# A change to a kernel

A Trainium2 kernel in raw Bass. Each change is traced through the code before it is run; then its result is given, and at the end why.

## The inputs

From the reference program:

~~~python
D_MODEL = 1024
BATCH = 1
SEQ = 256
DEPTH = 4
CHUNK = 64
N_MIXERS = 3
NORM_EPS = 1e-6
N_SUBLAYER_NORMS = 6
HG_EXPAND = 128
HG_HEADS = D_MODEL // HG_EXPAND
HG_F_DIM = HG_HEADS * HG_EXPAND
HG_V_DIM = D_MODEL // HG_HEADS
HG_BLOCK = 16
HG_MID = HG_BLOCK // 2
DA_HEAD_DIM = 64
DA_HEADS = D_MODEL // (2 * DA_HEAD_DIM)
DA_Q_BLOCK = 128
POOL_WINDOWS = (2, 4, 8, 16)
POOL_GROUPS = len(POOL_WINDOWS)
POOL_GROUP_DIM = D_MODEL // POOL_GROUPS
D_FF = 2816
N_A = (DEPTH + 2) // 3
N_B = (DEPTH + 1) // 3
N_C = DEPTH // 3
DEPTH_2 = 2
N_HYB = (DEPTH_2 + 1) // 2
N_REC = DEPTH_2 // 2
CONV_K = 4
D_SSM = D_MODEL
SSM_HEAD_DIM = 64
SSM_HEADS = D_SSM // SSM_HEAD_DIM
SSM_GROUPS = 2
SSM_STATE = 128
SSM_CONV_DIM = D_SSM + 2 * SSM_GROUPS * SSM_STATE
SSD_CHUNK = 128
FOX_HEAD_DIM = 128
FOX_HEADS = 8
D_FOX = FOX_HEADS * FOX_HEAD_DIM
Q_BLOCK = 128
HYB_IN = D_SSM + SSM_CONV_DIM + SSM_HEADS + 3 * D_FOX + FOX_HEADS
D_RNN = D_MODEL
RNN_BLOCKS = 8
RG_LRU_C = 8.0
def setup_inputs(seed=0):
    out = dict(first_inputs(seed))
    for name, value in second_inputs(seed + 1).items():
        if name != "x":
            out[name + "_2"] = value
    return out
def setup_inputs(seed=0):
    import zlib
    import numpy as np
    out = dict(_drawn_inputs(seed))
    spreads = {}
    factors = {'ssm_conv_b_2': 5.172,
     'ssm_d_2': 2.833,
     'ssm_norm_g_2': 10.138,
     'rec_b_a_2': 46.761,
     'rec_b_x_2': 21.878,
     'fox_b_f_2': 2.829}
    for name, (base, spread) in spreads.items():
        noise = np.random.default_rng([zlib.crc32(name.encode()), seed]).standard_normal(out[name].shape)
        drawn = base * np.exp(spread * noise) if base else spread * noise
        out[name] = __import__('jax').numpy.asarray(drawn.astype(out[name].dtype))
    for name, factor in factors.items():
        out[name] = (out[name] * factor).astype(out[name].dtype)
    return out
~~~

## The kernel

This version passes the check below. Parts that the changes do not touch are left out, as marked.

~~~python
import math
from contextlib import ExitStack
import numpy as np
import concourse.bass as bass
import concourse.mybir as mybir
from concourse.alu_op_type import AluOpType as ALU
F32 = mybir.dt.float32
F32R = mybir.dt.float32r
I32 = mybir.dt.int32
ACT = mybir.ActivationFunctionType
AX_X = mybir.AxisListType.X
P = 128
T = 256
TT = T // P
D = 1024
# ... lines 16 to 36 left out
FFN, HGRN, DIFF, POOL, HYB, REC = "ffn", "hgrn", "diff", "pool", "hyb", "rec"
# ... lines 38 to 44 left out
def build(nc, a, out):
    def ffn(n, gain):
        return dict(kind=FFN, gain=gain, segs=[
# ... lines 48 to 51 left out
    for l in range(4):
        g = VEC_GAIN1 + 6 * l
        subs.append(ffn(2 * l, g))
        if l % 3 == 0:
            j = l // 3
            subs.append(dict(kind=HGRN, gain=g + 2, layer=l, j=j, segs=[
                Segment(f"hgrn_in_{j}", 4 * D // PC, tokens=(4, 6, 9, 11)), out_proj(f"hgrn_out_{j}")]))
        elif l == 1:
            subs.append(dict(kind=DIFF, gain=g + 2, layer=l, segs=[Segment("diff_in", 3 * D // PC), out_proj("diff_out")]))
        else:
            subs.append(dict(kind=POOL, gain=g + 2, segs=[
                Segment("pool_in", D // PC), Segment("pool_group", 1, reads=0, whole=True), out_proj("pool_out")]))
        subs.append(ffn(2 * l + 1, g + 4))
    for l in range(2):
        g = VEC_GAIN2 + 6 * l
        subs.append(ffn(8 + 2 * l, g))
        if l == 0:
            subs.append(dict(kind=HYB, gain=g + 2, segs=[
                Segment("hyb_small_zx", 1 + (D + 1536) // PC), Segment("hyb_qkv", 3 * D // PC, first_half=1),
                Segment("hyb_out", 8, wide=4)]))
        else:
            subs.append(dict(kind=REC, gain=g + 2, segs=[
# ... lines 74 to 79 left out
    for n, s in enumerate(subs):
        s["n"], s["fill"] = n, fills
        fills += 1
        s["ls0"], s["it"], s["xw"] = log1ps, hgrns, token_mixers
# ... lines 84 to 100 left out
    with ctx:
# ... lines 102 to 113 left out
        xs = sb("xs", [P, KD, 2 * T], F32R)
# ... lines 115 to 128 left out
        MB = 10
# ... lines 130 to 143 left out
        mix = sb("mix", [P, MB, KD, T])
        hs = nc.alloc_sbuf_tensor_at("hs", [P, KF, 2 * T], F32R, offset=mix_offset)
        sq = mix[:, MB - 1]
        upd = mix[:, MB - 2]
        pp = ctx.enter_context(nc.psum_tensor("pp", [P, 4, 2 * T], F32))
        pm = ctx.enter_context(nc.psum_tensor("pm", [P, 4, 2 * T], F32))
# ... lines 150 to 181 left out
        def act_rec(act, s, read_out, split, rstd):
# ... lines 183 to 189 left out
            def hook(p):
                if p == 0:
                    act.wait_ge(sem("log1p_negabs"), s["ls0"] + 1)
                    nc.scalar.activation(rec_col[:, 0, :], rec_col[:, 0, :], ACT.Exp).then_inc(sem("log1p_exp"), 1)
                    return
                first_tap(p - 1)
                if p == 1:
                    act.wait_ge(sem("log1p_w"), s["ls0"] + 1)
                    nc.scalar.activation(rec_col[:, 3, :], rec_col[:, 1, :], ACT.Ln).then_inc(sem("log1p_ln"), 1)
                    for k in range(KD):
                        e = nc.scalar.activation(R_IN[:, k, :], h[:, k, :], ACT.Copy, scale=vec[:, k, s["gain"]:s["gain"] + 1])
                    e.then_inc(sem("rec_in"), 1)
            read_out(xseg, s, after_first=lambda: rstd(rpre[:, :], 2 * s["n"]), hook=hook)
# ... lines 203 to 243 left out
            def hook(p):
                if p == 0:
                    return
                if p == 1:
                    dve.wait_ge(sem("log1p_exp"), s["ls0"] + 1)
                    log1p_quotient(dve, *(rec_col[:, r, :] for r in range(3)))
                if p >= 2:
                    conv(p - 2)
                if p == 2:
                    dve.wait_ge(sem("log1p_ln"), s["ls0"] + 1)
                    v.tensor_tensor(rec_col[:, 3, :], rec_col[:, 3, :], rec_col[:, 2, :], ALU.add)
                    dve.drain()
                    v.scalar_tensor_tensor(rec_col[:, 4, :], rec_col[:, 5, :], 0.0, rec_col[:, 3, :], ALU.min, ALU.subtract)
                    dve.drain()
                    v.tensor_scalar(rec_col[:, 4, :], rec_col[:, 4, :], 8.0, None, ALU.mult)
                    dve.drain()
# ... lines 260 to 300 left out
        def pe_rec(pe, s, products, down_products, out_products, first_of, column_sums, keep_clock):
            products(s["segs"][0], xs, first=lambda: first_of(s), sums=lambda: column_sums(s), hook=lambda p: None)
# ... lines 303 to 348 left out
        PAD = 16
# ... lines 350 to 352 left out
        def act_pool(act, s, read_out, split, rstd):
            read_out(s["segs"][0], s, after_first=lambda: rstd(rpre[:, :], 2 * s["n"]), hook=lambda p: None)
# ... lines 355 to 365 left out
        def dve_pool(dve, s, read_out, split):
# ... lines 367 to 374 left out
            def means(g):
# ... lines 376 to 385 left out
                first = slice(PAD, 2 * PAD)
                v.tensor_tensor(P_FIRST, src[:, :, first], P_RC[:, g:g + 1, :].to_broadcast([P, 2, PAD]), ALU.mult)
                dve.drain()
                v.tensor_tensor(P_OUT[:, tiles, 0:PAD], P_FIRST, u[:, :, first], ALU.subtract).then_inc(sem("pool_means"), 1)
            def hook(p):
                if p == 0:
                    means(3)
                elif p >= 2:
                    means(4 - p)
# ... lines 395 to 397 left out
        def pe_pool(pe, s, products, down_products, out_products, first_of, column_sums, keep_clock):
            seg, order = s["segs"][1], (6, 7, 4, 5, 2, 3, 0, 1)
            begin, rows, rest = out_products
            products(s["segs"][0], xs, first=lambda: first_of(s), sums=lambda: column_sums(s), hook=lambda p: None)
# ... lines 402 to 430 left out
        def at(name, j):
            names = ("q", "k", "vt", "w", "wT")
            return at_slot(2 * names.index(name) + j % 2 if name in names else 10 + ("v", "sq", "r").index(name))
        def at_scores(hd):
            return mix[:, 1, 4 * (hd % 2):4 * (hd % 2) + 4, :].rearrange("p (g k) t -> p g (k t)", g=2)
        def at_col(hd, c):
            return flat_pair(at("w", hd))[:, 3 * P + c:3 * P + c + 1]
# ... lines 438 to 441 left out
        AT_DELAYS = dict(
            pe=(("scores0", 3), ("turn_values", 4), ("scores1", 4), ("turn0", 5), ("turn1", 6), ("values0", 6), ("values1", 7),
                ("sums", 8)),
            act=(("exp0", 3), ("values", 4), ("exp1", 4), ("wT0", 5), ("wT1", 6), ("square", 7), ("rstd", 8)),
            dve=(("max0", 3), ("weights0", 4), ("max1", 4), ("weights1", 5), ("out", 7), ("norm", 8)))
# ... lines 447 to 454 left out
        def pe_at_step(pe, s, groups):
            n0, dg, mm = 0, P // groups, nc.tensor.matmul
            def step(name, j):
                n = n0 + j + 1
                h = int(name[-1]) if name[-1] in "01" else 0
                m = 2 * (n - 1) + h + 1
                if name == "turn_values":
                    pe.wait_ge(sem("at_values_in"), n)
                    if j:
                        pe.wait_ge(sem("at_wT"), m - 1)
                    for c in range(4):
                        e = nc.tensor.transpose(pm[:, 2, c * P:(c + 1) * P], flat_pair(at("v", j))[:, c * P:(c + 1) * P], ident[:, :])
                    e.then_inc(sem("at_values_turned"), 1)
                elif name.startswith("scores"):
                    pe.wait_ge(sem("at_keys_in"), n)
                    if m > 1:
                        pe.wait_ge(sem("at_scores_read"), m - 1)
                    for g in range(groups):
                        rows = slice(g * dg, (g + 1) * dg)
                        for qt in range(TT):
                            e = mm(pm[:, g, AT_QT[qt]], at("q", j)[rows, h, qt * P:(qt + 1) * P], at("k", j)[rows, h, 0:(qt + 1) * P],
                                   start=True, stop=True)
                    e.then_inc(sem("at_scores"), 1)
                elif name.startswith("turn"):
                    pe.wait_ge(sem("at_weights"), m)
                    pe.wait_ge(sem("at_vt"), n if h == 0 else n)
                    if h:
                        pe.wait_ge(sem("at_wT"), m - 1)
                    for c in range(3):
                        e = nc.tensor.transpose(pm[:, 2, c * P:(c + 1) * P], flat_pair(at("w", h))[:, c * P:(c + 1) * P], ident[:, :])
                    e.then_inc(sem("at_turned"), 1)
                elif name.startswith("values"):
                    pe.wait_ge(sem("at_wT"), m)
                    if j and h == 0:
                        pe.wait_ge(sem("at_rstd"), n - 1)
                    vt, wT, o = flat_pair(at("vt", j)), flat_pair(at("wT", h)), h * T
                    v_tile = [vt[:, (2 * h + c) * P:(2 * h + c + 1) * P] for c in range(TT)]
                    mm(pm[:, 3, o:o + P], v_tile[0], wT[:, 0:P], start=True, stop=True)
                    mm(pm[:, 3, o + P:o + T], v_tile[0], wT[:, P:2 * P], start=True, stop=False)
                    mm(pm[:, 3, o + P:o + T], v_tile[1], wT[:, 2 * P:3 * P], start=False, stop=True).then_inc(sem("at_out"), 1)
                elif name == "sums":
                    pe.wait_ge(sem("at_squares"), n)
                    mm(pm[:, 3, :], ones[:, :], flat_pair(at("sq", j)), start=True, stop=True).then_inc(sem("at_sums"), 1)
            return step
        def act_at_step(act, s, groups, scale):
            n0 = 0
            def step(name, j):
                n = n0 + j + 1
                h = int(name[-1]) if name[-1] in "01" else 0
                m = 2 * (n - 1) + h + 1
                if name == "values":
                    act.wait_ge(sem("at_values_turned"), n)
                    nc.scalar.activation(flat_pair(at("vt", j)), pm[:, 2, :], ACT.Copy).then_inc(sem("at_vt"), 1)
                elif name.startswith("exp"):
                    act.wait_ge(sem("at_max"), m)
                    sc = at_scores(h)
                    for qt in range(TT):
                        for g in range(groups):
                            c = groups * qt + g
                            e = nc.scalar.activation(sc[:, g, AT_QT[qt]], sc[:, g, AT_QT[qt]], ACT.Exp, scale=scale,
                                                     bias=at_col(h, c), accum_out=at_col(h, AT_SUM + c))
                    e.then_inc(sem("at_exp"), 1)
                elif name.startswith("wT"):
                    act.wait_ge(sem("at_turned"), m)
                    nc.scalar.activation(flat_pair(at("wT", h))[:, 0:3 * P], pm[:, 2, 0:3 * P], ACT.Copy).then_inc(sem("at_wT"), 1)
                elif name == "square":
                    act.wait_ge(sem("at_out_read"), n)
                    nc.scalar.activation(at("sq", j), mix[:, 0, 2 * j:2 * j + 2, :], ACT.Square).then_inc(sem("at_squares"), 1)
                elif name == "rstd":
                    act.wait_ge(sem("at_sums"), n)
                    r = flat_pair(at("r", j))
                    nc.scalar.activation(r, pm[:, 3, :], ACT.Ln, bias=eps[:, 0:1], scale=1.0 / P)
                    act.drain()
                    nc.scalar.activation(r, r, ACT.Exp, scale=-0.5).then_inc(sem("at_rstd"), 1)
            return step
        def dve_at_step(dve, s, groups, scale, bias, factor, second, norm_gain):
            v, n0 = nc.vector, 0
            def step(name, j):
# ... lines 533 to 535 left out
                sc, w = at_scores(h), flat_pair(at("w", h))
# ... lines 537 to 570 left out
                elif name == "norm":
                    dve.wait_ge(sem("at_rstd"), n)
                    o = mix[:, 0, 2 * j:2 * j + 2, :]
                    v.scalar_tensor_tensor(o, o, norm_gain, at("r", j), ALU.mult, ALU.mult).then_inc(sem("at_normed"), 1)
            return step
        DA_SCALE = 64 ** -0.5
        def act_diff(act, s, read_out, split, rstd):
            step = act_at_step(act, s, 2, DA_SCALE)
            def hook(p):
                if p == 0:
                    act.wait_ge(sem("diff_lambda_sums"), 1)
                    nc.scalar.activation(small[:, 2:4], small[:, 0:2], ACT.Exp).then_inc(sem("diff_lambda_exp"), 1)
                at_steps("act", p, step)
            read_out(s["segs"][0], s, after_first=lambda: rstd(rpre[:, :], 2 * s["n"]), hook=hook)
            at_steps("act", 3 * KD // 2, step)
            read_out(s["segs"][1], s)
        def dve_diff(dve, s, read_out, split):
            v = nc.vector
            lam_init = 0.8 - 0.6 * math.exp(-0.3 * s["layer"])
            slope = [2.0 ** (-8.0 * (hd + 1) / 8) for hd in range(8)]
            step = dve_at_step(dve, s, 2, DA_SCALE, dist, lambda hd: -slope[hd] / DA_SCALE, small[:, 5:6], small[:, 6:7])
            def hook(p):
                if p == 0:
                    dve.drain()
                    dve.wait_ge(sem("rows_loaded"), 32)
                    lam = lamrow[:, :].rearrange("p (a b d) -> p a b d", a=2, b=2)
                    product = flat_pair(at("sq", 0))[:, 0:128].rearrange("p (a d) -> p a d", a=2)
                    v.tensor_tensor(product, lam[:, :, 0, :], lam[:, :, 1, :], ALU.mult)
                    dve.drain()
                    v.tensor_reduce(small[:, 0:2], product, AX_X, ALU.add).then_inc(sem("diff_lambda_sums"), 1)
                elif p == 1:
                    dve.wait_ge(sem("diff_lambda_exp"), 1)
                    v.tensor_tensor(small[:, 4:5], small[:, 3:4], small[:, 2:3], ALU.subtract)
                    v.tensor_scalar(small[:, 6:7], vec[:, 0, VEC_SUBLN:VEC_SUBLN + 1], 1.0 - lam_init, None, ALU.mult)
                    dve.drain()
                    v.tensor_scalar(small[:, 5:6], small[:, 4:5], -lam_init, None, ALU.add)
                    dve.drain()
                at_steps("dve", p, step)
            read_out(s["segs"][0], s, lambda p: at(*at_panel(p)), hook=hook)
            at_steps("dve", 3 * KD // 2, step)
            read_out(s["segs"][1], s)
        def pe_diff(pe, s, products, down_products, out_products, first_of, column_sums, keep_clock):
            step = pe_at_step(pe, s, 2)
            products(s["segs"][0], xs, first=lambda: first_of(s), sums=lambda: column_sums(s), hook=lambda p: at_steps("pe", p, step))
            at_steps("pe", 3 * KD // 2, step)
            out_products(s, mix[:, 0], lambda k: pe.wait_ge(sem("at_normed"), k // 2 + 1))
        HG_LEVELS = (16, 32, 64, 128)
        HG_GROUPS = KD // 2
        HG_G, HG_O = mix[:, 0], mix[:, 1]
        def hg_slot(n):
            return mix[:, 2 + n // 4, 2 * (n % 4):2 * (n % 4) + 2, :]
# ... lines 622 to 629 stand in the diff
        def blocks(buf, size):
            return hg_flat(buf).rearrange("p (n e l) -> p n e l", e=2, l=size)
        def tiles(buf):
            return hg_flat(buf).rearrange("p (c t) -> p c t", t=P)
        HG_PANELS = [(name[0], int(name[1])) for name in "f0 q0 f1 q1 v0 f2 v1 q2 f3 v2 q3 v3 g0 g1 g2 g3".split()]
        HG_FIRST = [HG_PANELS.index(("f", j)) for j in range(HG_GROUPS)]
        def hg_sum_bank(j):
            return (2, 2, 1, 2)[j]
        def hg_dst(p):
            kind, j = HG_PANELS[p]
            return HG_G[:, 2 * j:2 * j + 2, :] if kind == "g" else hg(kind, j)
        HG_DELAYS = [dict(
# ... lines 642 to 653 stand in the diff
                    if HG_FIRST[j] + d == p:
                        yield step, j
        def act_hgrn(act, s, read_out, split, rstd):
            it, n0 = s["it"], 4 * s["it"]
            def step(name, j):
                n, m0 = n0 + j + 1, 2 * it + j // 2
                f, b, d = hg("f", j), hg("b", j), hg("d", j)
                def exp_level(k):
                    L = HG_LEVELS[k]
                    act.wait_ge(sem(f"hgrn_exponents_{j % 2}"), 5 * m0 + k + 2)
                    x, e = blocks(hg(L, j), L), blocks(b, L)
                    if L == P:
                        for h in range(2):
                            nc.scalar.activation(x[:, h, 0, :], e[:, h, 0, :], ACT.Exp, scale=-1.0, bias=e[:, h, 0, L - 1:L])
                    else:
                        nc.scalar.activation(x[:, :, 0, :], hg_flat(hg("last", j))[:, 0:T].rearrange("p (n l) -> p n l", l=L),
                                             ACT.Exp)
                    nc.scalar.activation(x[:, :, 1, :], e[:, :, 1, :], ACT.Exp).then_inc(sem(f"hgrn_exp_{j % 2}"), 1)
                if name == "sigmoid":
                    if s["layer"] > 0 and j == 0:
                        act.wait_ge(sem("lower_bound_shifted"), 1)
                        nc.scalar.activation(lbw[:, :, 0:4], lbw[:, :, 0:4], ACT.Exp).then_inc(sem("lower_bound_exp"), 1)
                    act.wait_ge(sem("hgrn_projected"), n)
                    nc.scalar.activation(f, f, ACT.Sigmoid).then_inc(sem("hgrn_sigmoid"), 1)
                    nc.scalar.preload_act_table_set("natural_log_exp_and_others")
                elif name == "log":
                    act.wait_ge(sem("hgrn_forget"), n)
                    nc.scalar.activation(d, f, ACT.Ln).then_inc(sem("hgrn_log"), 1)
                elif name == "exp":
                    act.wait_ge(sem(f"hgrn_exponents_{j % 2}"), 5 * m0 + 1)
                    nc.scalar.activation(hg("qr", j), d, ACT.Exp)
                    nc.scalar.activation(hg("kr", j), d, ACT.Exp, scale=-1.0).then_inc(sem(f"hgrn_exp_{j % 2}"), 1)
                    exp_level(0)
                elif name in ("exp32", "exp64", "exp128"):
                    exp_level(HG_LEVELS.index(int(name[3:])))
                elif name == "rects":
                    act.wait_ge(sem(f"hgrn_scores_{j % 2}"), 3 * m0 + 2)
                    act.wait_ge(sem("hgrn_masked"), n)
                    at, ps = tiles(hg("at", j)), pm[:, 2, :].rearrange("p (c t) -> p c t", t=P)
                    for rows, cols in ((slice(0, 32), slice(32, 64)), (slice(64, 96), slice(96, P)), (slice(0, 64), slice(64, P))):
                        e = nc.scalar.activation(at[rows, :, cols], ps[rows, :, cols], ACT.Copy)
                    e.then_inc(sem(f"hgrn_copied_{j % 2}"), 1)
                elif name == "across":
                    act.wait_ge(sem(f"hgrn_scores_{j % 2}"), 3 * m0 + 3)
                    nc.scalar.activation(hg_flat(hg("across", j))[:, 0:T], pm[:, 3, 0:T], ACT.Copy).then_inc(sem(f"hgrn_copied_{j % 2}"), 1)
                elif name == "square":
                    act.wait_ge(sem("hgrn_out_read"), n)
                    nc.scalar.activation(hg("sq", j), HG_O[:, 2 * j:2 * j + 2, :], ACT.Square).then_inc(sem("hgrn_squares"), 1)
                elif name == "rstd":
                    act.wait_ge(sem("hgrn_sums"), n)
                    r = hg_flat(hg("r", j))
                    nc.scalar.activation(r, pm[:, hg_sum_bank(j), :], ACT.Ln, bias=eps[:, 0:1], scale=1.0 / P)
                    act.drain()
                    nc.scalar.activation(r, r, ACT.Exp, scale=-0.5).then_inc(sem("hgrn_rstd"), 1)
            steps_of = hg_steps_of("act", step)
            def silu_of(pairs):
                q = slice(2 * pairs[0], 2 * pairs[-1] + 2)
                act.wait_ge(sem("hgrn_gates"), n0 + pairs[-1] + 1)
                nc.scalar.activation(HG_G[:, q, :], HG_G[:, q, :], ACT.Silu).then_inc(sem("hgrn_silu"), 1)
            def hook(p):
                steps_of(p)
                if p == 14:
# ... lines 716 to 724 stand in the diff
            read_out(s["segs"][1], s)
        def hg_steps_of(engine, step):
            def hook(p):
                for name, j in hg_steps(engine, p):
                    step(name, j)
            return hook
        def dve_hgrn(dve, s, read_out, split):
            v = nc.vector
            it, n0 = s["it"], 4 * s["it"]
            if s["layer"] > 0:
                rows = vec[:, :, VEC_LB:VEC_LB + 4]
                v.tensor_reduce(lbw[:, :, 4:5], rows, AX_X, ALU.max)
                dve.drain()
                v.tensor_tensor(lbw[:, :, 0:4], rows, lbw[:, :, 4:5].to_broadcast([P, KD, 4]), ALU.subtract
                                ).then_inc(sem("lower_bound_shifted"), 1)
            def lower_bound():
                dve.wait_ge(sem("lower_bound_exp"), 1)
                v.tensor_reduce(lbw[:, :, 4:5], lbw[:, :, 0:4], AX_X, ALU.add)
                v.tensor_reduce(lbw[:, :, 5:6], lbw[:, :, 1:s["layer"] + 1], AX_X, ALU.add)
                dve.drain()
                v.reciprocal(lbw[:, :, 4:5], lbw[:, :, 4:5])
                dve.drain()
                v.tensor_tensor(lbw[:, :, 4:5], lbw[:, :, 4:5], lbw[:, :, 5:6], ALU.mult)
                dve.drain()
                v.tensor_scalar(lbw[:, :, 5:6], lbw[:, :, 4:5], -1.0, 1.0, ALU.mult, ALU.add)
            def step(name, j):
# ... lines 751 to 753 left out
                def exponents(level):
                    L = HG_LEVELS[level]
                    e = blocks(b, L)
                    if L < P:
                        v.tensor_tensor(hg_flat(hg("last", j))[:, 0:T].rearrange("p (n l) -> p n l", l=L),
# ... lines 759 to 775 left out
                if name == "forget":
# ... lines 777 to 786 left out
                elif name == "sums":
# ... lines 788 to 795 left out
                elif name == "operands":
                    dve.wait_ge(sem(f"hgrn_exp_{j % 2}"), 5 * m0 + 1)
                    v.tensor_tensor(hg("qr", j), hg("qr", j), q, ALU.mult)
                    v.tensor_tensor(hg("kr", j), hg("kr", j), k, ALU.mult).then_inc(sem(f"hgrn_operand_{j % 2}"), 1)
                    level(0)
                elif name in ("level32", "level64", "level128"):
                    level(HG_LEVELS.index(int(name[5:])))
                elif name == "mask":
                    dve.wait_ge(sem(f"hgrn_scores_{j % 2}"), 3 * m0 + 1)
                    for m, mask in enumerate((block_causal, sibling)):
                        e = v.copy_predicated(tiles(hg("at", j)),
                                              mask[:, :].rearrange("p (a t) -> p a t", a=1).to_broadcast([P, 4, P]).bitcast(I32),
                                              pm[:, m, :].rearrange("p (c t) -> p c t", t=P))
                        dve.drain()
                    v.memset(small[:, 0:1], 0.0).then_inc(sem("hgrn_masked"), 1)
                elif name == "out":
                    dve.wait_ge(sem("hgrn_out"), n)
                    v.tensor_copy(HG_O[:, heads, :], pm[:, 3, :].rearrange("p (h t) -> p h t", h=2)
                                  ).then_inc(sem("hgrn_out_read"), 1)
                elif name == "norm":
                    dve.wait_ge(sem("hgrn_rstd"), n)
                    gn = VEC_GNORM + s["j"]
                    v.scalar_tensor_tensor(HG_O[:, heads, :], HG_O[:, heads, :], vec[:, 0, gn:gn + 1], hg("r", j),
                                           ALU.mult, ALU.mult)
                    dve.drain()
            def gated(pair):
                q = slice(2 * pair, 2 * pair + 2)
                v.tensor_tensor(HG_O[:, q, :], HG_O[:, q, :], HG_G[:, q, :], ALU.mult).then_inc(sem("hgrn_gated"), 1)
            steps_of = hg_steps_of("dve", step)
            def hook(p):
                if p == 0:
                    for j in range(2):
                        v.memset(hg("at", j), 0.0)
                steps_of(p)
                if p == 14:
                    dve.wait_ge(sem("hgrn_silu"), 2 * it + 1)
                    for pair in range(2):
# ... lines 833 to 838 stand in the diff
                    gated(3)
            read_out(s["segs"][0], s, hg_dst, hook=hook)
            read_out(s["segs"][1], s)
        def pe_hgrn(pe, s, products, down_products, out_products, first_of, column_sums, keep_clock):
            mm = nc.tensor.matmul
            it, n0 = s["it"], 4 * s["it"]
            def step(name, j):
                n, m0 = n0 + j + 1, 2 * it + j // 2
                if name == "scores":
                    if j:
                        pe.wait_ge(sem("hgrn_masked"), n - 1)
                    pe.wait_ge(sem(f"hgrn_operand_{j % 2}"), 5 * m0 + 2)
                    for bank, kk, qq in ((0, "kr", "qr"), (1, HGB, HGB)):
                        for c in range(4):
                            e = mm(pm[:, bank, c * P:(c + 1) * P], tiles(hg(kk, j))[:, c, :], tiles(hg(qq, j))[:, c, :],
                                   start=True, stop=True)
                    e.then_inc(sem(f"hgrn_scores_{j % 2}"), 1)
                elif name == "rects":
                    if j:
                        pe.wait_ge(sem(f"hgrn_copied_{(j - 1) % 2}"), 2 * (2 * it + (j - 1) // 2) + 1)
                    if j >= 2:
                        pe.wait_ge(sem("hgrn_rstd"), n0 + j - 1)
                    pe.wait_ge(sem(f"hgrn_operand_{j % 2}"), 5 * m0 + 4)
                    for c in range(4):
                        for L, first in ((32, 0), (32, 64), (64, 0)):
                            x = tiles(hg(L, j))[:, c, :]
                            o = c * P + first
                            e = mm(pm[first:first + L, 2, o + L:o + 2 * L], x[:, first:first + L], x[:, first + L:first + 2 * L],
                                   start=True, stop=True)
                    e.then_inc(sem(f"hgrn_scores_{j % 2}"), 1)
                elif name == "across":
                    if j:
                        pe.wait_ge(sem("hgrn_out_read"), n - 1)
                    pe.wait_ge(sem(f"hgrn_operand_{j % 2}"), 5 * m0 + 5)
                    for h in range(2):
                        x = tiles(hg(P, j))
                        e = mm(pm[:, 3, h * P:(h + 1) * P], x[:, 2 * h, :], x[:, 2 * h + 1, :], start=True, stop=True)
                    e.then_inc(sem(f"hgrn_scores_{j % 2}"), 1)
                elif name == "out":
                    pe.wait_ge(sem(f"hgrn_copied_{j % 2}"), 2 * m0 + 2)
                    pe.wait_ge(sem("hgrn_masked"), n)
                    pe.wait_ge(sem("tokens_out"), s["segs"][0].t0 + j + 1)
                    vt, at, ax = tiles(hg("vt", j)), tiles(hg("at", j)), tiles(hg("across", j))
                    for h in range(2):
                        mm(pm[:, 3, h * T:h * T + P], vt[:, 2 * h, :], at[:, 2 * h, :], start=True, stop=True)
                        mm(pm[:, 3, h * T + P:h * T + T], vt[:, 2 * h + 1, :], at[:, 2 * h + 1, :], start=True, stop=False)
                        e = mm(pm[:, 3, h * T + P:h * T + T], vt[:, 2 * h, :], ax[:, h, :], start=False, stop=True)
                    e.then_inc(sem("hgrn_out"), 1)
                elif name == "sums":
                    pe.wait_ge(sem("hgrn_squares"), n)
                    pe.wait_ge(sem("hgrn_masked"), min(n + 1, n0 + 4))
                    if j < 2:
# ... lines 891 to 898 stand in the diff
            begin(s, 0)
            rows(s, HG_O, range(4), ((0, 0), (0, 1)), range(KD), gated)
            step("sums", 3)
            begin(s, 1)
            rows(s, HG_O, range(4), ((1, 0), (1, 1)), range(KD), gated)
            rows(s, HG_O, range(4, KD), ((0, 0), (0, 1)), range(KD), gated)
            rows(s, HG_O, range(4, KD), ((1, 0), (1, 1)), range(KD), gated)
            rest(s, HG_O)
        FOX_SCALE = P ** -0.5
        SSM_HD = D // SSM_H
        N_ZX = 1 + (D + 1536) // PC
        H_RAW = mix[:, 2, 4:6, :]
        H_DT, H_F = mix[:, 2, 4, :], mix[:, 2, 5, :]
        H_ACS, H_CUM = mix[:, 7, 4, :], mix[:, 7, 5, :]
        H_COLS = mix[:, 7, 6, 0:64].rearrange("p (a h) -> p a h", a=4)
        H_LAST, H_DECAY = mix[:, 7, 6, 64:80], mix[:, 7, 6, 80:96]
        H_CB = flat2(mix[:, 8])[:, 0:512].rearrange("p (g t) -> p g t", g=2)
        H_BT = mix[:, 8, 2, :]
        H_OUT_DECAY = flat2(mix[:, 8])[:, 4 * T:8 * T]
        H_XD = flat2(mix[:, 2])[:, 0:D]
        H_ST = flat2(mix[:, 9])[:, 0:D]
        H_YO = flat2(mix[:, 9])[:, D:2 * D]
        H_X, H_VT = mix[:, 1], mix[:, 5]
# ... lines 922 to 944 left out
        HYB_PLAN = dict(
            act={1: ["exp"], 2: ["ln"], 4: ["decay"], 7: ["silu_bc"], 11: ["silu_x"], 12: ["silu_z"], 16: ["states"],
# ... lines 947 to 952 left out
        def hyb_hook(engine, first, step):
            def hook(p):
                for name in HYB_PLAN[engine].get(first + p, []):
                    step(name)
            return hook
        def act_hyb(act, s, read_out, split, rstd):
            e_buf, w_buf, _, ln_buf = H_LOG1P
            def step(name):
                if name == "exp":
                    act.wait_ge(sem("log1p_negabs"), s["ls0"] + 1)
                    nc.scalar.activation(e_buf, e_buf, ACT.Exp).then_inc(sem("log1p_exp"), 1)
                    nc.scalar.activation(small[:, 0:1], vec[:, 0, VEC_A_LOG:VEC_A_LOG + 1], ACT.Exp).then_inc(sem("hyb_a"), 1)
                elif name == "ln":
                    act.wait_ge(sem("log1p_w"), s["ls0"] + 1)
                    nc.scalar.activation(ln_buf, w_buf, ACT.Ln).then_inc(sem("log1p_ln"), 1)
                elif name == "decay":
                    act.wait_ge(sem("hyb_decay_log"), 1)
                    nc.scalar.activation(H_DECAY, H_DECAY, ACT.Exp).then_inc(sem("hyb_decay"), 1)
                elif name == "silu_bc":
                    act.wait_ge(sem("hyb_conv"), 2)
                    nc.scalar.activation(mix[:, 7, 0:4, :], mix[:, 7, 0:4, :], ACT.Silu).then_inc(sem("hyb_silu"), 1)
                elif name == "silu_x":
                    act.wait_ge(sem("hyb_conv"), 6)
                    nc.scalar.activation(mix[:, 6], mix[:, 6], ACT.Silu).then_inc(sem("hyb_silu"), 1)
                elif name == "silu_z":
                    nc.scalar.activation(mix[:, 0], mix[:, 0], ACT.Silu).then_inc(sem("hyb_silu"), 1)
                    nc.scalar.preload_act_table_set("natural_log_exp_and_others")
                elif name == "states":
                    act.wait_ge(sem("hyb_states"), 1)
                    nc.scalar.activation(H_ST.rearrange("p (g c) -> p g c", g=2), pm[:, 2:4, :], ACT.Copy
                                         ).then_inc(sem("hyb_states_read"), 1)
                elif name == "out_decay":
                    act.wait_ge(sem("hyb_off"), 1)
                    nc.scalar.activation(H_OUT_DECAY.rearrange("p (g c) -> p g c", g=2), pm[:, 0:2, :], ACT.Exp
                                         ).then_inc(sem("hyb_decay_out"), 1)
            read_out(s["segs"][0], s, after_first=lambda: rstd(rpre[:, :], 2 * s["n"]), hook=hyb_hook("act", 0, step))
# ... lines 989 to 1164 left out
        def pe_hyb(pe, s, products, down_products, out_products, first_of, column_sums, keep_clock):
# ... lines 1166 to 1175 left out
            def step(name):
                if name == "columns":
                    pe.wait_ge(sem("hyb_scans"), 1)
                    for n, src in enumerate((H_DT, H_DT, H_ACS, H_ACS)):
                        nc.tensor.transpose(pm[:, 0, n * P:(n + 1) * P], src[:, chunk[n % 2]], ident[:, :])
                    mm(pm[:, 1, 0:SSM_H], H_ACS[:, P - 1:P].to_broadcast([P, P]), ident[:, 0:SSM_H], start=True, stop=True
                       ).then_inc(sem("hyb_cols"), 1)
                elif name == "cb":
                    pe.wait_ge(sem("hyb_silu"), 1)
                    for g in range(2):
                        nc.tensor.transpose(pm[:, 2, g * P:(g + 1) * P], B[g][:, chunk[0]], ident[:, :])
                        for c in range(TT):
                            e = mm(pm[:, 3, (2 * g + c) * P:(2 * g + c + 1) * P], B[g][:, chunk[c]], C[g][:, chunk[c]],
                                   start=True, stop=True)
                    e.then_inc(sem("hyb_cb"), 1)
                elif name == "turn_x":
                    pe.wait_ge(sem("hyb_silu"), 2)
                    pe.wait_ge(sem("hyb_cb_read"), 1)
                    turn(mix[:, 6], pm, "x_tokens")
                elif name == "states":
                    pe.wait_ge(sem("hyb_x"), 1)
                    for g in range(2):
                        e = mm(pm[:, 2 + g, :], H_BT[:, g * P:(g + 1) * P], H_XD[:, g * 512:(g + 1) * 512], start=True, stop=True)
                    e.then_inc(sem("hyb_states"), 1)
                elif name == "off":
                    pe.wait_ge(sem("hyb_states_read"), 1)
                    for k in range(KD):
                        o = slice((k % 4) * P, (k % 4) * P + P)
                        mm(pm[:, 2 + k // 4, o], H_ST[:, k * P:(k + 1) * P], C[k // 4][:, chunk[1]], start=True, stop=True)
                        for hd in (2 * k, 2 * k + 1):
                            r = SSM_HD * (hd % 2)
                            e = mm(pm[r:r + SSM_HD, k // 4, o], ident[:, hd:hd + 1].to_broadcast([P, SSM_HD]), H_ACS[:, chunk[1]],
                                   start=True, stop=True)
                    e.then_inc(sem("hyb_off"), 1)
            products(s["segs"][0], xs, first=lambda: first_of(s), sums=lambda: column_sums(s), hook=hyb_hook("pe", 0, step))
            products(s["segs"][1], xs, hook=hyb_hook("pe", N_ZX, step))
# ... lines 1212 to 1214 left out
            def scores(it):
# ... lines 1216 to 1227 left out
            scores(0)
            sums_on_all(0)
            pe.wait_ge(sem("values_turned_read"), 4)
            for it in range(SSM_H):
                if it < SSM_H - 1:
                    scores(it + 1)
# ... lines 1234 to 1326 left out
        def _(act):
# ... lines 1328 to 1333 left out
            def rstd(dst, n, width=D):
# ... lines 1335 to 1353 left out
            def open_first(s):
                act.wait_ge(sem("vectors_loaded"), 16)
                for c in range(4):
                    act.wait_ge(sem(f"x_loaded_{c}"), 16)
                    for k in range(max(1, 2 * c), 2 * c + 2):
                        nc.scalar.activation(xs[:, k, 0:T], h[:, k, :], ACT.Copy, scale=vec[:, k, s["gain"]:s["gain"] + 1]
# ... lines 1360 to 1363 left out
                for q in (slice(0, 4), slice(4, 6), slice(6, 8)):
                    if q.start == 6:
                        split(2)
                    nc.scalar.activation(sq[:, q, :], h[:, q, :], ACT.Square).then_inc(sem("squares_ready"), 1)
            def open_sublayer(s):
                for k in range(1, KD):
                    act.wait_ge(sem("h_ready"), KD * (s["n"] - 1) + k + 1)
                    nc.scalar.activation(xs[:, k, 0:T], h[:, k, :], ACT.Copy, scale=vec[:, k, s["gain"]:s["gain"] + 1]
# ... lines 1372 to 1374 left out
                    if k in (3, 5, 7):
                        q = slice(0 if k == 3 else k - 1, k + 1)
                        nc.scalar.activation(sq[:, q, :], h[:, q, :], ACT.Square).then_inc(sem("squares_ready"), 1)
            def square_output(s, pair):
# ... lines 1379 to 1383 left out
                nc.scalar.activation(sq[:, 2 * pair:2 * pair + 2, :], src, ACT.Square).then_inc(sem("squares_ready"), 1)
# ... lines 1385 to 1390 left out
            def close_sublayer(s):
                seg, n, g = s["segs"][-1], s["n"], s["gain"] + 1
                banks = in_banks[1]
                for t, k in enumerate((KD - 2, KD - 1)):
# ... lines 1395 to 1399 left out
                    nc.scalar.activation(sq[:, k, :], src, ACT.Square).then_inc(sem("last_squares"), 1)
                    e = nc.scalar.activation(upd[:, k, :], src, ACT.Copy, scale=vec[:, k, g:g + 1])
                e.then_inc(sem("output_scaled"), 1)
                rstd(rpost[:, :], 2 * n + 1)
            def copy_corr(banks, half):
                nc.scalar.activation(two(corr[:, half, :]), banks[:, :, T:2 * T], ACT.Copy).then_inc(sem("corr_copied"), 1)
            def ffn_in(s):
# ... lines 1407 to 1417 left out
                rstd(rpre[:, :], 2 * s["n"])
# ... lines 1419 to 1476 left out
            for s in subs:
# ... lines 1478 to 1484 left out
                else:
                    ACT_MIX[s["kind"]](act, s, read_out, split, rstd)
                close_sublayer(s)
        @block.vector
        def _(dve):
# ... lines 1490 to 1497 left out
            def hi_of_tile_0(s):
                v.tensor_scalar(xs[:, 0, 0:T], h[:, 0, :], vec[:, 0, s["gain"]:s["gain"] + 1], None, ALU.mult)
                dve.drain()
            def lo_of_tile(s, k):
                if k:
                    dve.wait_ge(sem("x_hi"), 7 * s["fill"] + k)
                v.scalar_tensor_tensor(xs[:, k, T:2 * T], h[:, k, :], vec[:, k, s["gain"]:s["gain"] + 1],
                                       xs[:, k, 0:T].bitcast(F32), ALU.mult, ALU.subtract).then_inc(sem("x_lo"), 1)
            def add_squares(dst, src):
                v.tensor_tensor(sq[:, dst, :], sq[:, dst, :], sq[:, src, :], ALU.add)
                dve.drain()
            def fold_squares(dst, src):
                v.tensor_tensor(sq[:, dst, :], sq[:, dst, :], sq[:, src, :], ALU.add).then_inc(sem("squares_added"), 1)
            def input_squares(s, part):
                first, n = slice(0, 2), s["n"]
                if part == 0:
                    dve.wait_ge(sem("squares_ready"), 6 * n + 1)
                    add_squares(first, slice(2, 4))
                    dve.wait_ge(sem("squares_ready"), 6 * n + 2)
                    add_squares(first, slice(4, 6))
                else:
                    dve.wait_ge(sem("squares_ready"), 6 * n + 3)
                    add_squares(first, slice(6, 8))
# ... lines 1521 to 1687 left out
        def _(pe):
# ... lines 1689 to 1698 left out
            def first_pair(seg, fill):
# ... lines 1700 to 1704 left out
                def rows(k, outputs):
                    for part in ("whi", "wlo") if k == 0 else ("wlo", "whi"):
# ... lines 1707 to 1710 left out
                        for half, ft in outputs:
                            bank, slot, c = in_banks[half][:, ft, :], (g + half) % SLOTS, k * PC + ft * P
                            if part == "whi":
                                e = mm(bank, whi[:, slot, c:c + P], xs[:, k, :], start=(k == 0), stop=(k == KD - 1))
                            else:
                                e = mm(bank[:, 0:T], wlo[:, slot, c:c + P], xs[:, k, 0:T], start=False, stop=False)
# ... lines 1717 to 1742 left out
            def panel_product(g, half, between=None):
                pe.wait_ge(sem("weights_lo"), splits_before[g] + 1)
                for ft in range(2):
                    for k in range(KD):
                        e = in_product(g, half, ft, xs, k)
# ... lines 1748 to 1750 left out
            def products(seg, x, first=None, hook=None, sums=None, whole_inputs=0):
                if first is not None:
                    first()
                    if hook is not None:
                        hook(0)
                        hook(1)
                for p in range(2 if first is not None else 0, seg.panels):
                    bank_free(seg, p)
                    if p in seg.tokens:
                        pe.wait_ge(sem("x_whole"), whole_inputs)
                        token_product(seg.g0 + p, (p + seg.first_half) % 2)
                    else:
                        panel_product(seg.g0 + p, (p + seg.first_half) % 2, between=sums if p == 2 else None)
                    if hook is not None:
                        hook(p)
            def ffn_in(s):
                seg = s["segs"][0]
                first_of(s)
                for p in range(2, seg.panels):
                    bank_free(seg, p)
                    panel_product(seg.g0 + p, p % 2, between=(lambda: column_sums(s)) if p == 2 else None)
# ... lines 1772 to 1798 left out
            def column_sums(s):
                pe.wait_ge(sem("squares_added"), 3 * s["n"] + 1)
                if s["tokens"]:
                    for t in range(TT):
                        mm(pm[:, 3, T + t:T + t + 1], sq[:, 0, t * P:(t + 1) * P], ones[:, 0:1], start=True, stop=True)
                mm(psum_stat, ones[:, :], sq[:, 0, :], start=True, stop=True).then_inc(sem("squares_summed"), 1)
# ... lines 1805 to 1807 left out
            def first_of(s):
                keep_clock(5 if s["n"] else 7)
                first_pair(s["segs"][0], s["fill"])
            def first_sums(s):
                pe.wait_ge(sem("squares_added"), 3 * s["n"] + 2)
                mm(psum_stat, ones[:, :], sq[:, 0, :], start=True, stop=False)
            def output_sums(s):
                pe.wait_ge(sem("squares_added"), 3 * s["n"] + 3)
                mm(psum_stat, ones[:, :], sq[:, 4, :], start=False, stop=False)
                pe.wait_ge(sem("last_squares"), 2 * s["n"] + 2)
                mm(psum_stat, ones[:, :], sq[:, 7, :], start=False, stop=True).then_inc(sem("squares_summed"), 1)
# ... lines 1819 to 1852 left out
            for s in subs:
# ... lines 1854 to 1859 left out
                else:
                    last = (out_begin, out_rows, out_rest) if s["kind"] in (POOL, HGRN) else out_products
                    PE_MIX[s["kind"]](pe, s, products, down_products, last, first_of, column_sums, keep_clock)
# ... lines 1863 to 1944 left out
~~~

## The check

Each version is built for the chip and then run in the instruction-level simulator with its race detector on. The run must end, and the outputs must be finite and agree with the reference within bounds. A version can fail by a data race, a semaphore race, a deadlock, NaN or inf, wrong values, a read of memory that it has not written, or a refusal by the build. The simulator fills memory that was never written with NaN and refuses most reads of bytes that still belong to an earlier tile.

## Change 1, to the kernel above

~~~diff
--- before.py
+++ after.py
@@ -622,8 +622,8 @@
         def hg(name, j):
             if name == "vt" and j < 3:
                 return two((gate, silu, hid)[j][:, :])
-            twice = ("f", "q", "k", "b", "d", "qr", "kr", 16, 32, 64, 128, "at", "across", "last")
-            once = ("vt", "sq", "r")
+            twice = ("f", "q", "k", "b", "d", "qr", "kr", 16, 32, 64, 128, "at", "across", "last", "r")
+            once = ("vt", "sq")
             return hg_slot(2 * twice.index(name) + j % 2 if name in twice else 2 * len(twice) + once.index(name))
         def hg_flat(buf):
             return buf.rearrange("p h t -> p (h t)")
@@ -642,12 +642,12 @@
             act=dict(sigmoid=0, log=2, exp=3, exp32=4, exp64=5, exp128=6, rects=7, across=8, square=10, rstd=11),
             dve=dict(forget=1, sums=2, operands=3, level32=4, level64=5, mask=6, level128=6, out=9, norm=11),
             pe=dict(scores=5, rects=7, across=8, out=9, sums=11))] * (HG_GROUPS - 2) + [dict(
-            act=dict(sigmoid=0, log=2, exp=3, exp32=4, exp64=5, exp128=6, rects=7, across=7, square=9, rstd=10),
-            dve=dict(forget=1, sums=2, operands=3, level32=4, level64=5, mask=6, level128=6, out=8, norm=10),
+            act=dict(sigmoid=0, log=2, exp=3, exp32=4, exp64=5, exp128=6, rects=7, across=7, square=9),
+            dve=dict(forget=1, sums=2, operands=3, level32=4, level64=5, mask=6, level128=6, out=8),
             pe=dict(scores=5, rects=7, across=7, out=8, sums=10)), dict(
-            act=dict(sigmoid=0, log=2, exp=3, exp32=4, exp64=5, exp128=6, rects=6, across=7),
+            act=dict(sigmoid=0, log=2, exp=3, exp32=4, exp64=5, exp128=6, rects=6),
             dve=dict(forget=1, sums=2, operands=3, level32=4, level64=5, mask=5, level128=6),
-            pe=dict(scores=5, rects=6, across=7))]
+            pe=dict(scores=5, rects=6))]
         def hg_steps(engine, p):
             for j in range(HG_GROUPS):
                 for step, d in HG_DELAYS[j][engine].items():
@@ -716,9 +716,11 @@
                     nc.scalar.preload_act_table_set("silu_and_others")
                     silu_of(range(3))
                 elif p == 15:
-                    step("square", 3)
+                    step("across", 3)
                     silu_of(range(3, 4))
                     nc.scalar.preload_act_table_set("natural_log_exp_and_others")
+                    step("square", 3)
+                    step("rstd", 2)
                     step("rstd", 3)
             read_out(s["segs"][0], s, after_first=lambda: rstd(rpre[:, :], 2 * s["n"]), hook=hook,
                      token_dst=lambda p: hg_flat(hg("vt", HG_PANELS[p][1])))
@@ -833,6 +835,7 @@
                         gated(pair)
                 elif p == 15:
                     step("out", 3)
+                    step("norm", 2)
                     gated(2)
                     step("norm", 3)
                     dve.wait_ge(sem("hgrn_silu"), 2 * it + 2)
@@ -891,8 +894,12 @@
                         pe.wait_ge(sem(f"hgrn_copied_{(j + 1) % 2}"), 2 * (2 * it + (j + 1) // 2) + 1)
                     mm(pm[:, hg_sum_bank(j), :], ones[:, :], hg_flat(hg("sq", j)), start=True, stop=True).then_inc(sem("hgrn_sums"), 1)
             begin, rows, rest = out_products
-            products(s["segs"][0], xs, first=lambda: first_of(s), sums=lambda: column_sums(s), hook=hg_steps_of("pe", step),
-                     whole_inputs=s["xw"] + 1)
+            steps_of = hg_steps_of("pe", step)
+            def hook(p):
+                if p == 15:
+                    step("across", 3)
+                steps_of(p)
+            products(s["segs"][0], xs, first=lambda: first_of(s), sums=lambda: column_sums(s), hook=hook, whole_inputs=s["xw"] + 1)
             def gated(k):
                 pe.wait_ge(sem("hgrn_gated"), n0 + k // 2 + 1)
             step("out", 3)
~~~

### Trace

1. The hunks in order.
 - `hg`: "r" moves into `twice`, and `once` becomes ("vt", "sq"). This renumbers slots in mix plane 9.
 - `HG_DELAYS` j=2: ACT `rstd` and DVE `norm` are removed. j=3: ACT and PE `across` are removed.
 - ACT hook p=15: `across` 3, silu pair 3, preload, `square` 3, `rstd` 2, `rstd` 3.
 - DVE hook p=15: `norm` 2 goes after `out` 3 and before `gated(2)`.
 - PE: a new hook runs `across` 3 at p=15 before `steps_of(15)`.

2. Slots. `hg_slot(n)` is `mix[:, 2 + n // 4, ...]` and `MB = 10`, so n runs from 0 to 31. `twice` now has 15 names. Names f to "last" keep 0..27, r gets 28 (even j) and 29 (odd j), vt for j=3 gets 30, and sq gets 31. Before, vt/sq/r held 28/29/30. The highest slot, 31, is plane 9 pair 3, in bounds. No allocation grows.

3. Plane 9 is also the general `sq`. Could the input squares still be live there? PE reads `sq[:, 0]` in `column_sums`, at panel 2. `HG_FIRST` is [0, 2, 5, 8]. The first write of slot 31 is `square` 0 at p=10, behind `hgrn_out_read`, which follows PE `out` 0 at p=9. Slot 28 is first written by `rstd` 0 at p=11, behind PE `sums` 0. Slot 29 comes at p=13. vt 3 is token panel 11, whose product PE issues after `column_sums`. DVE's folds of the other pairs precede `squares_added`, on which PE waited. All are ordered.

4. At the far end, `square_output` and `close_sublayer` write pairs 0..3, which are slots 28..31. An output needs every k, and `gated(k)` on PE waits up to n0+4. DVE issues that increment after `norm` 2 and `norm` 3, each with a drain, so the reads of 28 and 29 are done. Slots 30 and 31 are last read by PE `out` 3 and `sums` 3, issued before the remaining rows. The Trainium skill's TensorE page says matmuls start and end in program order. This closes.

5. Step placement by hand.
 - p=13: PE scores 3, out 2, sums 1; DVE norm 1, out 2, level64 3, mask 3; ACT rstd 1, exp64 3.
 - p=14: PE rects 3; ACT square 2, exp128 3, rects 3; DVE level128 3.
 - p=15, PE: across 3, sums 2, then after products out 3 and later sums 3.
 - p=15, ACT: across 3, silu 3, square 3, rstd 2, rstd 3.
 - p=15, DVE: out 3, norm 2, gated 2, norm 3, gated 3.
 Every removed delay entry reappears exactly once.

6. Is there a cycle at p=15? Take it=0, n0=0, m0=1 for j=3.
 - PE across 3 waits `hgrn_out_read` 3 (DVE p=13) and `hgrn_operand_1` 10 (DVE p=14). It raises `hgrn_scores_1` to 6.
 - PE sums 2 waits squares 3 (ACT p=14) and masked 4 (DVE p=13).
 - ACT across 3 waits scores_1 6 and raises `hgrn_copied_1` to 4.
 - PE out 3 waits copied_1 4.
 - DVE out 3 waits `hgrn_out` 4 and raises out_read to 4.
 - ACT square 3 waits out_read 4.
 - ACT rstd 2 waits sums 3, already issued ahead of PE out 3.
 - DVE norm 2 waits rstd 3, and DVE gives its out_read before that.
 - PE sums 3 waits squares 4. ACT rstd 3 waits sums 4. DVE norm 3 waits rstd 4.
 This is a chain with no back edge. For it=1 the values shift alike.

7. Silu 3 now precedes square 3. Does `hgrn_gates` 4 still arrive? Its increment is in lines left out. In the old order DVE's hook at p=15 waited for the second silu while that silu needed gates 4, so the increment cannot lie behind DVE's hook 15 in a passing kernel. Nor can it lie behind ACT's own hook. The new silu has the same wait and no fresh dependency. It touches `HG_G` pair 3, while `gated(2)` reads pair 2.

8. The r write-after-read. `rstd` 2 writes slot 28, which `norm` 0 read at p=11. ACT waits sums 3, behind squares 3, behind out_read 3. DVE out 2 (p=13) comes after norm 0 and its `dve.drain()`. `rstd` 3 writes slot 29, read by norm 1. Within p=13, `hg_steps` yields j=1 before j=2, and `rstd` 3 depends on out 3 anyway. Does `rstd` 3 overwrite what norm 2 still reads? It uses 29 and norm 2 uses 28. This closes; with the single old slot it would have been open.

9. sq is still single. `square` 3 writes slot 31, read by PE sums 2. ACT waits out_read 4, which needs PE out 3, issued after sums 2. Earlier pairs: sums 0 precedes out 1 at p=11, and sums 1 precedes out 2 at p=13, by j order. Ordered.

10. PSUM. `hg_sum_bank` is (2, 2, 1, 2).
 - Bank 1: sums 2 writes after masked 4, so DVE's mask reads are over. `rstd` 2 now reads it after out 3, perhaps while PE runs the output rows. Do the rows write pm bank 1? `rows` and `begin` are left out. `in_banks` is used by products while attention occupies all four pm banks, which points to pp. The printed pm writers after that point are sums 3 (bank 2) and the statistics after output.
 - Bank 2: sums 3 waits squares 4, raised after ACT's rects 3 copy in queue order.
 - Bank 3: across 3 waits for DVE's read of out 2. out 3 waits for ACT's across copy. DVE reads after `hgrn_out`.
 No two engines share a bank unordered.

11. Semaphores. `hgrn_scores_1`, `hgrn_sums` and `hgrn_out` rise only on PE, and `hgrn_rstd`, `hgrn_squares` and `hgrn_copied_1` only on ACT, each in j order. PE rects 3 waits rstd 2, given at p=13, so moving rstd 2's step cannot starve it. No wait can be met by a different engine's increment.

12. DVE values. out 3 writes `HG_O` pair 3 and norm 2 works on pair 2, so they are disjoint. norm 2 drains before gated(2). norm 3 reads pair 3 after that drain. Pair 2's r is written by rstd 2, complete at its increment.

13. ACT tables. Copy and Silu run under silu, then the preload of natural_log_exp comes before both Ln/Exp pairs. The Trainium skill's ScalarE page names that set as holding exp and ln, and describes cheap functions as filler in every set. Square is also used around those tables in the printed code.

14. Forecast. No fault was found. The riskiest new access is ACT's late write of r for j=2 into slot 28 and DVE's delayed read. It is closed by the sums/squares/out_read chain on one side and `dve.wait_ge(sem("hgrn_rstd"), n)` on the other. The late read of bank 1 leans on unprinted output-row lines, a small remaining doubt. The version is expected to pass.

Verdict before the run: it passes the check (chance of passing: 92 in 100).

### Result

The version passed the check. It also gave the right result on a Trainium2 chip.

## Why change 1 passed

A near version failed with a data race:

~~~text
RaceCondition: Single-core race (core 0)
WRITE(mix) without proper synchronization with prior op READ(mix) which is DVE instruction #300, but this WRITE is only synchronized with DVE instructions through #299.
Prior Instruction I-4477 : DVE TensorScalarPtr wait:S[hgrn_rstd]>=3 out=[dt.float32@mix_set+3072:[[20480, 128], [1, 512]]] in=[dt.float32@mix_set+3072:[[20480, 128], [1, 512]], dt.float32@vec_set+60:[[528, 128], [1, 1]], dt.float32@mix_set+19456:[[20480, 128], [1, 512]]] op0=AluOpType.mult reverse0=False op1=AluOpType.mult reverse1=False apply_transpose=False is_tensor_scalar_addr=False is_scalar_tensor_tensor=True is_tensor_tensor_scan=False negate_second_output=False 
[cut]
~~~

From that version to this one:

~~~diff
--- before.py
+++ after.py
@@ -623,6 +623,6 @@
             if name == "vt" and j < 3:
                 return two((gate, silu, hid)[j][:, :])
-            twice = ("f", "q", "k", "b", "d", "qr", "kr", 16, 32, 64, 128, "at", "across", "last")
-            once = ("vt", "sq", "r")
+            twice = ("f", "q", "k", "b", "d", "qr", "kr", 16, 32, 64, 128, "at", "across", "last", "r")
+            once = ("vt", "sq")
             return hg_slot(2 * twice.index(name) + j % 2 if name in twice else 2 * len(twice) + once.index(name))
         def hg_flat(buf):
~~~

The weak place is ACT's `rstd` for j=3 overwriting `r` while DVE's `norm` for j=2 still reads it. DVE now runs `step("out", 3)` before `step("norm", 2)`. The chain behind `rstd` 3 is `hgrn_sums` 4, `hgrn_squares` 4, `hgrn_out_read` 4. It reaches only DVE's `out` 3, so it does not cover `norm` 2.

With `"r"` in `twice`, j=2 uses slot 28 and j=3 uses slot 29, so the two never touch the same bytes. Slot reuse at distance two is ordered: `norm` 0 comes before DVE's `out` 2, and `norm` 1 before it at panel 13. `rstd` 2 and `rstd` 3 wait behind that `out` or a later one.

The near version kept `r` in `once`, at slot 30. Its message shows this: the reader waits `S[hgrn_rstd]>=3`, works on `mix_set+3072` (`HG_O` pair 2) and reads `mix_set+19456`. That is 9 × 2048 + 2 × 512, slot 30. The write is synchronized only through DVE #299, just before reader #300; #299 is likely `out` 3. The writer is cut off, and is likely the `Ln` of `rstd` 3.

The rule comes from the code and message: a wait covers only the DVE instructions up to the one whose increment it follows.

The trace in hindsight. The forecast was right. Step 8 decided it: it puts `rstd` 3 in slot 29 and `norm` 2 in slot 28, and says that the single old slot would have been open, which the near version's message confirms. Step 14 calls the slot 28 write the riskiest; the near miss was the write by `rstd` 3, which step 8 had closed.

Step 7 rested on left-out lines for `hgrn_gates`, and step 10 guessed that the output rows use pp rather than pm bank 1. The passing run shows no race or hang from either in the simulator; the stated chip run gave the right result.

To carry over. When a change delays a reader past the instruction whose increment the next writer's waits lead back to, check whether both use the same slot; here only the second copy of `r` separates them.
